# A change to a kernel

A Trainium2 kernel in raw Bass. Each change is traced through the code before it is run; then its result is given, and at the end why.

## The inputs

From the reference program:

~~~python
D_MODEL = 2048
BATCH = 1
SEQ = 256
DEPTH = 2
DEC_BATCH = 8
DEC_SEQ = 1
PAST_LEN = 1024
PAGE_SIZE = 128
N_A = DEPTH // 2
N_B = DEPTH - N_A
D_RNN = D_MODEL
N_RNN_HEADS = 8
RNN_BLOCK = D_RNN // N_RNN_HEADS
RG_CONV = 4
RG_C = 8.0
N_HEADS = 16
Q_LORA = 512
KV_LORA = 512
NOPE_DIM = 128
ROPE_DIM = 64
V_DIM = 128
ROPE_THETA = 10000.0
ATTN_SCALE = 1.0 / math.sqrt(NOPE_DIM + ROPE_DIM)
Q_BLOCK = 128
D_FF = 3 * D_MODEL
FFN_CONV = 3
EPS = 1e-6
kernel_name = "yoco_rglru_mla_convffn_step"
~~~

The reference program's inputs, by name, type and shape:

~~~text
x_prompt: float32 [1, 256, 2048]
x_sample: float32 [8, 1, 2048]
state_rglru_h: float32 [1, 8, 2048]
state_rglru_conv: float32 [1, 8, 3, 2048]
state_ffn_conv: float32 [2, 8, 2, 6144]
cache_kv_latent: float32 [80, 128, 512]
cache_k_rope: float32 [80, 128, 64]
page_table: int32 [8, 8]
norm_g: float32 [2, 4, 2048]
w_rg_in: float32 [1, 2048, 4096]
conv_rg_w: float32 [1, 4, 2048]
conv_rg_b: float32 [1, 2048]
w_rg_a: float32 [1, 8, 256, 256]
b_rg_a: float32 [1, 2048]
w_rg_i: float32 [1, 8, 256, 256]
b_rg_i: float32 [1, 2048]
rg_lambda: float32 [1, 2048]
w_rg_o: float32 [1, 2048, 2048]
kv_in_g: float32 [2048]
w_dkv: float32 [2048, 576]
kv_norm_g: float32 [512]
w_uk: float32 [512, 16, 128]
w_uv: float32 [512, 16, 128]
w_dq: float32 [1, 2048, 512]
q_norm_g: float32 [1, 512]
w_uq: float32 [1, 512, 16, 192]
w_mla_o: float32 [1, 2048, 2048]
w_ffn_g: float32 [2, 2048, 6144]
w_ffn_u: float32 [2, 2048, 6144]
ffn_conv_w: float32 [2, 3, 6144]
ffn_conv_b: float32 [2, 6144]
w_ffn_d: float32 [2, 6144, 2048]
~~~

## The kernel

This version passes the check below. Parts that the changes do not touch are left out, as marked.

~~~python
from contextlib import ExitStack
import concourse.bass as bass
from concourse import mybir
F32 = mybir.dt.float32
F32R = mybir.dt.float32r
I32 = mybir.dt.int32
ALU = mybir.AluOpType
ACT = mybir.ActivationFunctionType
AX = mybir.AxisListType
ds = bass.ds
P = 128
D = 2048
KT = D // P
S = 256
NB = 8
T = S + NB
# ... lines 17 to 20 left out
NOPE, ROPE, LORA = 128, 64, 512
LT = LORA // P
PAGES, PAGE = 8, 128
PHYS = (NB * PAGES * 5) // 4
KEYS = PAGES * PAGE + NB
# ... lines 26 to 39 left out
C_UK = C_UQ + 12
C_UV = C_UK + 8
C_MO = C_UV + 8
# ... lines 43 to 64 left out
PT_QN = PT_KVN + LT
PT_END = PT_QN + LT
PT_TILES = -(-PT_END // P)
K_ID = 0
# ... lines 69 to 99 left out
def build(nc, I, O):
    with ExitStack() as ctx:
        def sem(name):
            return ctx.enter_context(nc.semaphore(name))
        at = [16512]
        def sb(name, shape, dt, offset=None):
            size = 4
            for n in shape[1:]:
                size *= n
            if offset is None:
                offset = at[0]
                at[0] += -(-size // 32) * 32
            assert offset + size <= 229344, (name, offset + size)
            return nc.alloc_sbuf_tensor_at(name, list(shape), dt, offset=offset)
        x = sb("x", [P, KT, T], F32)
        raw = sb("raw", [P, RAW, 4, 256], F32)
        hi_at = at[0]
        hi = sb("hi", [P, SPLIT, 4, 256], F32R)
        lo_at = at[0]
        lo = sb("lo", [P, SPLIT, 4, 256], F32R)
        pt_at = at[0]
# ... lines 121 to 124 left out
        rf_at = at[0]
        rf = sb("rf", [P, T], F32)
        ssum_at = at[0]
# ... lines 128 to 134 left out
        rg_at = at[0]
        rg_tail = sb("rg_tail", [P, 3 + NB, KT], F32)
        h_tail = sb("h_tail", [P, 1 + NB, KT], F32)
        ff_at = at[0]
        ff_tail = sb("ff_tail", [P, 2 + NB, FT], F32)
        at[0] += ((96) - at[0]) % 128
        xn_at = at[0]
        xnh = sb("xnh", [P, KT, T], F32R)
        xnl_at = at[0]
        xnl = sb("xnl", [P, KT, T], F32R)
        h_at = at[0]
        hh = sb("hh", [P, KT, T], F32R)
        hl = sb("hl", [P, KT, T], F32R)
        f_at = at[0]
        f = sb("f", [P, KT, T], F32)
        free_at = at[0]
# ... lines 151 to 174 left out
        sq = sb("sq", [P, 2, T], F32, free_at + 6 * TILE2)
        gw_at = free_at + 7 * TILE2
        gw = sb("gw", [P, 2, 4, 256], F32, gw_at)
        cwr = sb("cwr", [P, RG_ROWS, 2], F32, ff_at + T * 4)
        gp = sb("gp", [P, 2, GATE_ROWS, 2], F32, ff_at + T * 4 + 256)
        gneg = sb("gneg", [P, 2, 2], F32, ff_at + T * 4 + 448)
        cT = sb("cT", [P, LT, T], F32, free_at)
        cTh = sb("cTh", [P, LT, T], F32R, free_at + 2 * TILE2)
        cTl = sb("cTl", [P, LT, T], F32R, free_at + 4 * TILE2)
        krT = sb("krT", [P, T], F32, free_at + 6 * TILE2)
        mla_at = free_at + 6 * TILE2 + T * 4
        cqh = sb("cqh", [P, LT, T], F32R, mla_at)
        cql = sb("cql", [P, LT, T], F32R, mla_at + 2 * TILE2)
        pre = sb("pre", [P, LT, T], F32, f_at)
        prk = sb("prk", [P, T], F32, f_at + 2 * TILE2)
        sqs = sb("sqs", [P, LT, T], F32, f_at + 3 * TILE2)
        preq = sb("preq", [P, LT, T], F32, f_at + 5 * TILE2)
        rot = sb("rot", [P, 2, T], F32, f_at + 7 * TILE2)
        qn = sb("qn", [P, H, T], F32, xn_at)
        qr = sb("qr", [P, H // 2, T], F32, xnl_at)
        mid_at = xnl_at + 4 * TILE2
        ukT = sb("ukT", [P, 8, LORA], F32, h_at + 16 * LORA * 2)
        qrow = sb("qrow", [P, LORA], F32, pt_at + 2208)
        qlat = sb("qlat", [P, LT, NB, 32], F32, mid_at)
        cnew = sb("cnew", [P, LORA], F32, mid_at + 4096)
        qrz = sb("qrz", [P, 2, NB, 32], F32, mid_at + 6144)
        ptab = sb("ptab", [1, NB * PAGES], I32, mid_at + 8192)
        olat = sb("olat", [P, LT, H + 4, NB], F32, rg_at)
        small_at = rg_at + 2560
        stats = sb("stats", [P, 16], F32, small_at)
        own_s = sb("own_s", [32, NB], F32, small_at + 64)
        gmax = sb("gmax", [32, 8], F32, small_at + 96)
        pmax = sb("pmax", [P, 1], F32, small_at + 128)
        nmax = sb("nmax", [P, 1], F32, small_at + 160)
# ... lines 209 to 226 stand in the diff
        pTs = sb("pTs", [P, 2, 3 * P], F32, pt_at)
        rows = sb("rows", [P, 4, 512], F32, h_at)
        yrows = sb("yrows", [P, 9, 512], F32, h_at)
        end_rows = sb("end_rows", [P, 2, 512], F32, xnl_at)
        x_last = sb("x_last", [P, NB, KT], F32, xnl_at + 4096)
        f_last = sb("f_last", [P, NB, KT], F32, xnl_at + 4096 + 512)
        spread = sb("spread", [NB, NB, KT], F32, xnl_at + 4096 + 1024)
        x_rows = sb("x_rows", [P, 9, 512], F32, free_at)
        acc = [ctx.enter_context(nc.psum_tensor(f"acc{n}", [P, 512], F32)) for n in range(4)]
        mis = [ctx.enter_context(nc.psum_tensor(f"mis{n}", [P, 512], F32)) for n in range(4)]
        YX_BANKS, YF_BANKS = (mis[0], mis[2]), (mis[1], acc[0], acc[1])
        pT_ps, o_ps = (mis[2], acc[1]), (acc[3], mis[3])
        ident = kc[:, K_ID:K_ID + P]
        cos_ = kc[:, K_COS:K_COS + T]
        sin_ = kc[:, K_SIN:K_SIN + T]
        mask = kc[:, K_MASK:K_MASK + P]
        swap = kc[:, K_SWAP:K_SWAP + P]
        s = Semaphores()
        s.hi_ready = sem("hi_ready")
        s.lo_ready = sem("lo_ready")
        s.chunk_used = sem("chunk_used")
# ... lines 248 to 308 left out
        s.q_zero = sem("q_zero")
# ... lines 310 to 313 left out
        s.sel_step = sem("sel_step")
        s.s_scored = sem("s_scored")
# ... lines 316 to 321 left out
        s.s_turned = sem("s_turned")
# ... lines 323 to 351 left out
        s.page_in = [[sem(f"page_in{n}_{g}") for g in range(PAGES)] for n in range(3)]
# ... lines 353 to 367 left out
        def latent_unit(tokens, dst):
            m = dst.shape[0]
            return [piece(cT[:, k, tokens], m, P * k, [dst[:, P * k:P * k + P]]) for k in range(LT)], [(m, 0, 512)]
        mid = [
# ... lines 372 to 380 left out
            ([piece(krT[0:ROPE, 0:P], P, 0, [O["p_kr"][0, 0:P, :]], ROPE),
              piece(krT[0:ROPE, P:S], P, ROPE, [O["p_kr"][0, P:S, :]], ROPE),
              piece(tail_rows(h_tail, slice(0, 1)), KT, P, joined(O["p_h"][0, :, :])),
              piece(krT[0:ROPE, S:T], NB, 2 * P, [O["s_kr"][:, 0, :]], ROPE)],
# ... lines 385 to 420 left out
            row_plan += [
                (base, I["state_ffn_conv"][l].rearrange("b k (j p) -> (b k j) p", p=P)),
                (base + 2 * NB * FT, I["ffn_conv_w"][l].rearrange("k (j p) -> (k j) p", p=P)),
                (base + (2 * NB + 3) * FT, I["ffn_conv_b"][l:l + 1].rearrange("a (j p) -> (a j) p", p=P)),
            ]
        row_pieces = []
        for base, src in row_plan:
            r = 0
            while r < src.shape[0]:
                t, q = divmod(base + r, P)
                m = min(src.shape[0] - r, P - q)
                row_pieces.append((q, t, src[r:r + m, :]))
                r += m
        NORM_TILE = PT_NORM // P
        PT_ORDER = (5, 0, 1, 2, 3, 4)
        row_pieces.sort(key=lambda piece: (piece[1] < NORM_TILE, piece[1]))
        norm_pieces = [piece for piece in row_pieces if piece[1] >= NORM_TILE]
        late_pieces = row_pieces[len(norm_pieces):]
        TURN_BANKS = (mis[2], mis[3], acc[0], acc[1])
# ... lines 440 to 445 stand in the diff
        def copied(engine, n):
            engine.wait_ge((s.pg_even, s.pg_odd)[n % 2], n // 2 + 1)
        @block.sync
        def _(sp):
            def chunk(c, src, dst=None, off=0, part=0):
                if part == 0 and c >= RAW:
                    sp.wait_ge(s.lo_ready, off + (c - RAW + 1))
                if part == 0 and C_UK <= c - RAW < C_UV:
                    sp.wait_ge(s.chunk_used, off + (c - RAW + 1))
                if part == 0 and C_UV <= c - RAW < C_MO:
                    sp.wait_ge(s.sv_done, (c - RAW - C_UV) // 2 + 1)
                dst = raw[:, c % RAW, :, :] if dst is None else dst
                sp.dma_start(dst, src).then_inc(s.raw_loaded[c % RAW], 16)
            def rows4(w, q, col, n=256):
                return w[512 * q:512 * q + 512, ds(col, n)].rearrange("(k p) n -> p k n", p=P)
            def stream(w, c0, col0, pairs):
                with sp.Fori(0, pairs // 2) as i:
                    for a in range(2):
                        for q in range(4):
# ... lines 465 to 501 left out
            for q in range(4):
                for e in range(2):
                    c = C_KR + q
                    chunk(c, rows4(I["w_dkv"], q, LORA, ROPE),
# ... lines 506 to 530 left out
            sp.wait_ge(s.chunk_used, C_UK)
# ... lines 532 to 534 left out
            for u in range(8):
                chunk(C_UV + u, rows4(I["w_uv"].rearrange("c h d -> c (h d)"), 0, 256 * u))
            sp.wait_ge(s.lq_done, 4)
            pages(1)
            sp.wait_ge(s.chunk_used, C_UV)
# ... lines 540 to 562 left out
        def _(pool):
# ... lines 564 to 624 left out
                    pool.tensor_tensor(sq_pair[:, :, :], tiles, tiles, ALU.mult).then_inc(s.sq_step, 1)
                    pool.wait_ge(s.sq_step, done + 2 * j)
                    pool.tensor_tensor(sq_sum[:, :, :], sq_sum[:, :, :], sq_pair[:, :, :], ALU.add)\
                        .then_inc(s.sq_step, 1)
            def ffn(l, cs0, cw0):
                with pool.Fori(0, SECTIONS) as sec:
                    with pool.Fori(0, 8) as i:
                        pool.wait_ge(s.conv_step, sec * 80 + i * 10 + cs0)
                        columns(cwf[:, :, :], PT_FF + l * FF_ROWS * FT, FF_ROWS, FT, sec * 16 + i * 2)\
                            .then_inc(s.cw_ready, 1)
                        g = G_FFN0 if l == 0 else G_FFN1
                        pool.wait_ge(s.acc_read, sec * 48 + i * 4 + (2 * g + 2))
                        pool.tensor_copy(ff_tail[:, :, ds(sec * 16 + i * 2, 2)].rearrange("p r k -> p k r"), gs[:, :, S - 2:T])\
                            .then_inc(s.tail_saved, 1)
            squares(0, G_RGO)
            ffn(0, CS_FFN0, 8)
            squares(1, G_DQ - KT // 2)
            pool.wait_ge(s.chunk_used, C_UQ)
            pool.dma_start(ptab[0:1, :], I["page_table"].rearrange("(a b) n -> a (b n)", a=1)).then_inc(s.ptab_in, 16)
            pool.memset(qlat[:, :, :, :], 0.0).then_inc(s.q_zero, 1)
# ... lines 645 to 650 stand in the diff
            pool.wait_ge(s.ptab_in, 16)
            pool.wait_ge(s.chunk_used, C_UK)
            for b in range(NB):
                numbers = page_numbers(mybir.EngineType.Pool, b)
                if b >= 3:
                    pool.wait_ge(s.s_out, b - 2)
                for g, page in enumerate(numbers):
                    pool.dma_start(kpage[:, b % 3, g, :], kcache[ds(page, 1), :, :].rearrange("a k c -> k (a c)"))\
                        .then_inc(s.key_in[b % 3][g // 4], 16)
            squares(2, G_MO)
            ffn(1, CS_FFN1, 32)
            pool.wait_ge(s.chunk_used, C_FFN1 + FFN_CHUNKS - 32)
            pool.tensor_copy(x_last[:, :, :], x[:, :, S:T].rearrange("p k b -> p b k")).then_inc(s.spread_set, 1)
            pool.tensor_copy(spread[:, :, :], ident[0:NB, 0:NB].rearrange("p (b a) -> p b a", a=1)
                             .to_broadcast([NB, NB, KT])).then_inc(s.spread_set, 1)
            squares(3, G_END - KT // 2)
            pool.wait_ge(s.shifted, 32)
        def latent_base(c):
            if c < C_DKV:
                return PT_NORM + 4 * KT + 4 * ((c - C_DQ) // 2)
# ... lines 671 to 682 left out
        def _(act):
            def split(c, off=0, e=None):
                act.wait_ge(s.raw_loaded[c % RAW], (off * 2) + loaded(c))
                if e is None and c >= SPLIT:
                    act.wait_ge(s.chunk_used, off + (c - SPLIT + 1))
                if e is not None and e >= AHEAD:
                    act.wait_ge(s.chunk_used, c - SPLIT - AHEAD + 1)
                n = split_width(c)
                act.activation(high_at(c, e)[:, :, 0:n], raw[:, c % RAW, :, 0:n], ACT.Copy).then_inc(s.hi_ready, 1)
            def split_by_rows(c, base, e=None):
                act.wait_ge(s.raw_loaded[c % RAW], loaded(c))
                whole = C_KR <= c < C_KR + 4
                if whole:
                    act.wait_ge(s.chunk_used, C_DQ + 8)
                elif e is None:
                    act.wait_ge(s.chunk_used, c - SPLIT - (4 if c >= C_KR + 4 and c < C_UQ else 0) + 1)
                elif e >= AHEAD:
                    act.wait_ge(s.chunk_used, c - SPLIT - AHEAD + 1)
                n = split_width(c)
                for k in range(4):
                    dst = kr_w[:, c - C_KR, k, :] if whole else high_at(c, e)[:, k, 0:n]
                    last = act.activation(dst, raw[:, c % RAW, k, 0:n], ACT.Copy,
                                          scale=PT[:, base + k:base + k + 1])
                last.then_inc(s.hi_ready, 1)
            def high_pair(src, done, tile):
                for m in range(2):
                    act.wait_ge(s.h_full, done + (m + 1))
                    act.activation(hh[:, ds(tile + m, 1), :], src[:, m:m + 1, :], ACT.Copy).then_inc(s.h_hi, 1)
# ... lines 711 to 718 left out
            def scaled(j):
                act.activation(f[:, j, :], f[:, j, :], ACT.Copy,
# ... lines 721 to 733 left out
            def block_ramp(n, base, xt, split_c, last=12):
# ... lines 735 to 738 left out
                for j in range(KT):
                    act.wait_ge(s.x_tile, xt + j + 1)
                    if base is None:
                        ins = act.activation(xnh[:, j, :], x[:, j, :], ACT.Copy)
                    else:
                        ins = act.activation(xnh[:, j, :], x[:, j, :], ACT.Copy, scale=PT[:, base + j:base + j + 1])
# ... lines 745 to 752 left out
            def params(n):
# ... lines 754 to 757 left out
                act.activation(PT[:, 512 * k:512 * k + w], bank[:, 0:w], ACT.Copy).then_inc(s.pt_ready, 1)
# ... lines 759 to 766 left out
            for j in range(KT):
# ... lines 768 to 770 left out
                act.activation(xnh[:, j, :], x[:, j, :], ACT.Copy, scale=PT[:, PT_NORM + j:PT_NORM + j + 1])\
# ... lines 772 to 904 left out
            norm(preq, sqs, LT)
            for c in range(C_DKV + 10, C_DKV + 12):
                split_by_rows(c, latent_base(c))
            root(N_CQ, LORA)
            for c in range(C_UQ, C_UQ + 3):
                split(c)
            act.wait_ge(s.c_step, LT)
            act.activation(cqh[:, :, :], preq[:, :, :], ACT.Copy).then_inc(s.c_hi, 1)
            split(C_UQ + 3)
            def rows_out(n):
# ... lines 915 to 917 left out
                for m, col, w in plan[n][1]:
                    last = act.activation(row_slot(n)[0:m, col:col + w], row_bank(n)[0:m, col:col + w], ACT.Copy)
                last.then_inc(s.out_rows, 1)
            for e in range(12):
                split(C_UQ + 4 + e)
                if e == 0:
                    act.wait_ge(s.acc_read, 2 * G_UQ)
                    norm(pre, sqs, LT)
                if e == 2:
                    root(N_C, LORA)
                if e == 6:
                    act.wait_ge(s.c_step, 2 * LT)
                    act.activation(cTh[:, :, :], cT[:, :, :], ACT.Copy).then_inc(s.c_hi, 1)
                if e in ROWS_AT:
                    rows_out(ROWS_AT[e])
            act.wait_ge(s.acc_read, 2 * G_UK)
            def query_rows(q):
                act.wait_ge(s.lq_done, q + 1)
                if q:
                    act.wait_ge(s.ql_turned, q)
                act.activation(qrow[:, :], mis[2][:, :], ACT.Copy).then_inc(s.lq_copied, 1)
            def latent_queries(q):
# ... lines 940 to 946 stand in the diff
                if u >= 4:
                    act.wait_ge(s.lq_done, (h - 8) // 4 + 1)
                act.activation(ukT[:, h % 8, :], mis[0][:, :], ACT.Copy).then_inc(s.uk_even, 1)
                if 1 <= u <= 4:
                    split(C_UK + 3 + u)
                if u >= 2:
                    (latent_queries if u % 2 else query_rows)((u - 2) // 2)
            act.wait_ge(s.cn_turned, 1)
            act.activation(cnew[0:NB, :], mis[0][0:NB, :], ACT.Copy).then_inc(s.cn_ready, 1)
            act.wait_ge(s.sh_done, 1)
            for e in range(2):
                rows_e = slice(ROPE * e, ROPE * e + ROPE)
                heads = qrz[rows_e, e, :, 0:H].rearrange("p b (g e) -> p b g e", e=2)
                turned = mis[1][rows_e, 0:NB * H // 2].rearrange("p (g b) -> p b g", b=NB)
                act.activation(heads[:, :, :, 1 - e], turned, ACT.Copy).then_inc(s.sh_ready, 1)
                act.activation(heads[:, :, :, e], qr[rows_e, :, S:T].rearrange("p g b -> p b g"), ACT.Copy)\
                    .then_inc(s.sh_ready, 1)
            query_rows(3)
# ... lines 965 to 975 stand in the diff
                act.activation(prob_s[:, 0:2 * P], mis[0][:, 0:2 * P], ACT.Exp, scale=ATTN_SCALE,
                               bias=nmax[:, 0:1], accum_out=psum2[:, 0:1]).then_inc(s.s_exp, 1)
                act.activation(prob_s[0:32, 2 * P:2 * P + NB], own_s[:, :], ACT.Exp, scale=ATTN_SCALE,
                               bias=nmax[0:32, 0:1], accum_out=psum2[0:32, 1:2]).then_inc(s.s_exp, 1)
            def sample_turned(b):
                act.wait_ge(s.s_turned, b + 1)
# ... lines 982 to 988 stand in the diff
                    sample_exp(b - 1)
                page_copy(b, 2)
                key_copy(b, 0)
                page_copy(b, 4)
                page_copy(b, 6)
                key_copy(b, 1)
                if b:
                    sample_turned(b - 1)
            sample_exp(NB - 1)
            act.wait_ge(s.s_scored, NB)
            split(C_UV)
            sample_turned(NB - 1)
            split(C_UV + 1)
            def exps(h):
                k = h % 2
                act.wait_ge(s.sm_step, 6 * h + 5)
                act.activation(sm[:, k, 0:P], sm[:, k, 0:P], ACT.Exp, scale=ATTN_SCALE,
                               bias=stats[:, 8 * k + 2:8 * k + 3],
                               accum_out=stats[:, 8 * k + 4:8 * k + 5]).then_inc(s.sm_exp, 1)
                act.activation(sm[:, k, P:3 * P], sm[:, k, P:3 * P], ACT.Exp, scale=ATTN_SCALE,
                               bias=stats[:, 8 * k + 3:8 * k + 4],
                               accum_out=stats[:, 8 * k + 5:8 * k + 6]).then_inc(s.sm_exp, 1)
            def heads_out(h):
                act.wait_ge(s.o_ps, h + 1)
                act.activation(hh[:, h, 0:S], o_ps[h % 2][:, 0:S], ACT.Copy).then_inc(s.o_hi, 1)
                if h % 2:
                    split(C_UV + 4 + h // 2)
            exps(0)
            act.wait_ge(s.sv_done, 4)
            act.activation(svals[:, :, :].rearrange("p q v -> p (q v)"), acc[1][:, :], ACT.Copy).then_inc(s.sv_copied, 1)
            split(C_UV + 2)
            split(C_UV + 3)
            for h in range(H):
# ... lines 1022 to 1028 left out
                act.activation(pTs[:, h % 2, :], pT_ps[h % 2][:, 0:3 * P], ACT.Copy).then_inc(s.pT_ready, 1)
                if h == 0:
                    act.wait_ge(s.sv_turned, 1)
                    act.activation(hh[:, :, S:T], acc[3][:, :].rearrange("p (h c) -> p h c", c=32)[:, :, 0:NB],
                                   ACT.Copy).then_inc(s.sv_hi, 1)
# ... lines 1034 to 1039 left out
            act.wait_ge(s.chunk_used, C_MO)
# ... lines 1041 to 1051 left out
            def x_out(n):
                act.wait_ge(s.x_turned, n + 1)
                act.activation(x_rows[:, n, :], YX_BANKS[n % 2][:, :], ACT.Copy).then_inc(s.x_copied, 1)
# ... lines 1055 to 1063 left out
            act.activation(f_last[:, :, :], f[:, :, S:T].rearrange("p k b -> p b k"), ACT.Copy).then_inc(s.f_scaled, 1)
# ... lines 1065 to 1067 left out
            act.activation(x_rows[:, 8, 0:P], acc[2][:, 0:P], ACT.Copy).then_inc(s.x_copied, 1)
        @block.vector
        def _(dve):
# ... lines 1071 to 1174 left out
            def conv_in(n):
                if n >= 2:
                    dve.wait_ge(s.chunk_used, C_RGX + 4 * n + 4)
                    dve.wait_ge(s.tail_saved, n - 1)
                else:
                    dve.wait_ge(s.chunk_used, C_RGX + 7 + n)
                banks = mis[0:2] if n == 0 else acc[2 * (n % 2):2 * (n % 2) + 2]
# ... lines 1182 to 1277 left out
            def gelu_pair(i, a, following=True):
# ... lines 1279 to 1283 left out
                dve.wait_ge(s.chunk_used, i * 8 + (C_RGY + 4 * a + 4))
                for m in range(2):
                    evac(dve.tensor_tensor(gs[:, m, :], acc[2 * a + m][:, 0:T], rx[:, :], ALU.mult))
# ... lines 1287 to 1307 left out
            def project(c0, g0):
                def column(i, a):
                    for c in range(4):
                        split(c0 + 4 + 4 * a + c, off=i * 8)
                    dve.wait_ge(s.chunk_used, i * 8 + (c0 + 4 * a + 4))
                    for m in range(2):
                        evac(dve.tensor_copy(f_tile(i * 4 + (2 * a + m)), acc[(2 * (g0 + a) + m) % 4][:, 0:T]))
# ... lines 1315 to 1318 left out
            def block_end(b, n_f, c_last, take, split_c):
# ... lines 1320 to 1331 left out
                dve.wait_ge(s.chunk_used, c_last + 1)
# ... lines 1333 to 1387 left out
            def section(l, c0, g0, h0, sec):
# ... lines 1389 to 1393 left out
                def up_out():
                    for m in range(2):
                        evac(dve.tensor_tensor(us[:, m, :], acc[acc_u + m][:, 0:T], rx[:, :], ALU.mult))
# ... lines 1397 to 1406 left out
                def pair(i, lead=True):
# ... lines 1408 to 1411 left out
                    dve.wait_ge(s.chunk_used, off + (c0 + 4))
                    gate_out(i, acc[acc_g:acc_g + 2])
# ... lines 1414 to 1419 left out
                    dve.wait_ge(s.chunk_used, off + (c0 + 8))
                    up_out()
                    product(i)
                if sec == 0:
                    dve.wait_ge(s.chunk_used, c0 + 8)
# ... lines 1425 to 1439 left out
                def column(i, a):
                    for c in range(4):
                        split(c0 + 68 + 4 * a + c, off=i * 8)
                    dve.wait_ge(s.chunk_used, i * 8 + (c0 + 64 + 4 * a + 4))
                    for m in range(2):
                        evac(take(i * 4 + (2 * a + m), acc[(2 * (g0 + a) + m) % 4][:, 0:T]))
# ... lines 1446 to 1454 left out
            def last_copy(g):
                return lambda m: dve.tensor_copy(f_tile(KT - 2 + m), acc[2 * (g % 2) + m][:, 0:T])
            def last_add(g):
                return lambda m: dve.tensor_tensor(f_tile(KT - 2 + m), acc[2 * (g % 2) + m][:, 0:T],
# ... lines 1459 to 1467 left out
            def copies(g, dst, c_last, scale=True, banks=None):
                dve.wait_ge(s.chunk_used, c_last + 1)
                for m in range(2):
                    src = (banks or acc[2 * (g % 2):2 * (g % 2) + 2])[m][:, 0:T]
# ... lines 1472 to 1481 left out
            dve.wait_ge(s.chunk_used, C_KR + 4)
# ... lines 1483 to 1486 left out
            for k in range(LT):
# ... lines 1488 to 1497 left out
            def latent_keys(n):
# ... lines 1499 to 1501 left out
                elif n == 2:
                    dve.tensor_tensor(rot[:, 0, :], prk[:, :], cos_, ALU.mult).then_inc(s.kr_step, 1)
                    dve.wait_ge(s.kr_rot, 1)
                    dve.tensor_tensor(krT[:, :], mis[2][:, 0:T], sin_, ALU.mult).then_inc(s.kr_step, 1)
                    dve.wait_ge(s.kr_step, 2)
                    dve.tensor_tensor(krT[:, :], krT[:, :], rot[:, 0, :], ALU.add).then_inc(s.kr_step, 1)
# ... lines 1508 to 1510 left out
                elif n == 7:
                    dve.wait_ge(s.c_hi, 2)
                    dve.tensor_tensor(cTl[:, :, :], cT[:, :, :], cTh[:, :, :].bitcast(F32), ALU.subtract)\
                        .then_inc(s.c_ready, 1)
                if n in (4, 5):
                    for k in range(2 * n - 8, 2 * n - 6):
                        dve.scalar_tensor_tensor(out=cT[:, k, :], in0=pre[:, k, :],
# ... lines 1518 to 1531 left out
                        copies(G_UQ + 3 * g4 + e, lambda m: qn[:, 4 * g4 + 2 * e + m, :], c, False)
                    else:
                        copies(G_UQ + 3 * g4 + e, lambda m: qr[:, 2 * g4 + m, :], c, False)
                    latent_keys(3 * g4 + e)
                    if e == 0 and g4:
                        rope(2 * g4 - 2)
                        rope(2 * g4 - 1)
            for u in range(8):
                h = 2 * u + 1
                dve.wait_ge(s.uk_turned, h + 1)
                if u >= 4:
                    dve.wait_ge(s.lq_done, (h - 9) // 4 + 1)
                dve.tensor_copy(ukT[:, h % 8, :], mis[1][:, :]).then_inc(s.uk_odd, 1)
                if u == 0:
                    rope(6)
                    rope(7)
                elif u <= 4:
                    split(C_UK + 3 + u)
                dve.wait_ge(s.chunk_used, C_UK + u + 1)
                for m in range(2):
# ... lines 1552 to 1558 stand in the diff
                    dve.wait_ge(s.s_step, 12 * b + n)
                def step(ins):
                    ins.then_inc(s.s_step, 1)
                dve.wait_ge(s.s_scored, b + 1)
                step(dve.tensor_tensor(own_s[:, :], mis[0][0:32, 2 * P:2 * P + NB],
                                       kc[0:32, K_OWN + NB * b:K_OWN + NB * b + NB], ALU.add))
                step(dve.tensor_reduce(pmax[:, :], mis[0][:, 0:2 * P], AX.X, ALU.max))
                after(1)
                step(dve.tensor_reduce(gmax[:, 4:5], own_s[:, :], AX.X, ALU.max))
                after(2)
                for j in range(4):
                    step(dve.tensor_copy(gmax[:, j:j + 1], pmax[32 * j:32 * j + 32, :]))
                after(7)
                step(dve.tensor_reduce(gmax[:, 5:6], gmax[:, 0:5], AX.X, ALU.max))
                after(8)
                for j in range(4):
                    step(dve.tensor_scalar(nmax[32 * j:32 * j + 32, :], gmax[:, 5:6], -ATTN_SCALE, None, ALU.mult))
            def sample_inverse(b):
                dve.wait_ge(s.s_sum, b + 1)
                dve.tensor_reduce(rsum[:, 1:2], mis[3][:, 0:2], AX.X, ALU.add).then_inc(s.s_inv, 1)
                dve.wait_ge(s.s_inv, 2 * b + 1)
                dve.reciprocal(rsum[:, 0:1], rsum[:, 1:2]).then_inc(s.s_inv, 1)
            def sample_scale(b):
                dve.wait_ge(s.s_out, b + 1)
                dve.wait_ge(s.s_inv, 2 * b + 2)
                dve.tensor_scalar(sout[:, :], mis[3][:, :], rsum[:, 0:1], None, ALU.mult).then_inc(s.s_norm, 1)
            def latent_out(b):
                dve.wait_ge(s.so_turned, b + 1)
                dve.tensor_copy(olat[:, :, 0:H, b:b + 1].rearrange("p c h b -> p c (h b)"),
                                mis[2][:, 0:LT * H].rearrange("p (c h) -> p c h", c=LT)).then_inc(s.ol_ready, 1)
            dve.tensor_reduce(sel[:, :], ident.rearrange("p (j h) -> p h j", h=32), AX.X, ALU.add)\
                .then_inc(s.sel_step, 1)
            dve.memset(psum2[:, :], 0.0).then_inc(s.sel_step, 1)
            dve.memset(olat[:, :, H:H + 4, :], 0.0).then_inc(s.sel_step, 1)
# ... lines 1593 to 1598 stand in the diff
                if b >= 2:
                    latent_out(b - 2)
                for g in range(1, PAGES, 2):
                    page_copy(b, g)
                if b:
                    sample_inverse(b - 1)
                    sample_scale(b - 1)
            sample_max(NB - 1)
            latent_out(NB - 2)
            dve.wait_ge(s.s_out, NB - 2)
            split(C_UV)
            sample_inverse(NB - 1)
            sample_scale(NB - 1)
            split(C_UV + 1)
            latent_out(NB - 1)
            def soft_a(h):
                k = h % 2
                sc = mis[k]
                dve.wait_ge(s.scored, h + 1)
                diag = sm[:, k, :].rearrange("p (b q) -> p b q", q=P)[:, 0:3:2, :]
# ... lines 1619 to 1629 left out
            def values(u):
                dve.wait_ge(s.chunk_used, C_UV + u + 1)
                if u >= 2:
                    dve.wait_ge(s.o_ps, 2 * (u - 1))
                dve.tensor_copy(Vs[:, u % 2, :, :].rearrange("p m n -> p (m n)"), acc[2 * ((G_UV + u) % 2)][:, :])\
                    .then_inc(s.acc_read, 2)
            def heads_out(h):
# ... lines 1637 to 1639 left out
                if h % 2:
                    split(C_UV + 4 + h // 2)
            soft_a(0)
            values(0)
            split(C_UV + 2)
            split(C_UV + 3)
            for h in range(H):
# ... lines 1647 to 1659 left out
                if h == 0:
                    dve.wait_ge(s.sv_hi, 1)
                    dve.tensor_tensor(hl[:, :, S:T], acc[3][:, :].rearrange("p (h c) -> p h c", c=32)[:, :, 0:NB],
# ... lines 1663 to 1682 left out
            dve.scalar_tensor_tensor(out=yrows[:, 8, 0:P], in0=acc[3][:, 0:P], scalar=rf_t[:, 3:4],
                                     in1=x_rows[:, 8, 0:P], op0=ALU.mult, op1=ALU.add).then_inc(s.y_step, 1)
        @block.tensor
        def _(pe):
# ... lines 1687 to 1690 left out
            def group(c, n, g, xh, xl, ready, g_off=0, c_off=0, tiles=2, between=None, banks=None, free=None, after=None,
                      early=None):
                banks = banks or acc[2 * (g % 2):2 * (g % 2) + 2]
# ... lines 1694 to 1700 left out
                for q in range(n):
# ... lines 1702 to 1714 left out
                    last.then_inc(s.chunk_used, 1)
                    if after:
                        after(q)
            def first_pair(c, g, xbase, ahead=True, after=None):
                banks = (mis[0:2], acc[2 * ((g + 1) % 2):2 * ((g + 1) % 2) + 2])
                pe.wait_ge(s.acc_read, 2 * g)
                for q in range(4):
                    for k in range(4):
                        kk = 4 * q + k
                        pe.wait_ge(s.xn_ready, xbase + kk + 1)
                        for a in range(2):
# ... lines 1726 to 1733 left out
                            if k == 3:
                                last.then_inc(s.chunk_used, 1)
                        if after:
                            after(kk)
            def last_group(c, g, ready):
                pe.wait_ge(s.acc_read, 2 * (g - 1))
                for m in range(2):
                    for q in range(4):
# ... lines 1742 to 1744 left out
                        for k in range(4):
                            kk = 4 * q + k
                            w = (slice(None), (c + q) % SPLIT, k, slice(m * P, m * P + P))
                            last = mm3(acc[2 * (g % 2) + m][:, 0:T], hi[w], lo[w], hh[:, kk, :], hl[:, kk, :],
                                       start=kk == 0, stop=kk == KT - 1)
                        if m:
                            last.then_inc(s.chunk_used, 1)
# ... lines 1752 to 1782 left out
            def turn_params(n):
# ... lines 1784 to 1791 left out
                for k in range(4 * g, min(4 * g + 4, PT_TILES)):
                    m = min(P, PT_END - P * k)
                    last = pe.transpose(bank[:, P * (k % 4):P * (k % 4) + m], ptrows[0:m, k, :], ident[0:m, 0:m])
                last.then_inc(s.turned, 1)
            def turn_x(j):
# ... lines 1797 to 1803 left out
                for t in range(2):
                    pe.transpose(bank[:, P * t:P * t + P], xrows[:, t, P * j:P * j + P], ident)
                pe.transpose(bank[:, S:T], xsrows[:, P * j:P * j + P], ident[0:NB, 0:NB]).then_inc(s.turned, 1)
# ... lines 1807 to 1879 left out
            for q in range(4):
# ... lines 1881 to 1886 left out
                last.then_inc(s.chunk_used, 1)
# ... lines 1888 to 1892 left out
            def turn_out(n):
                if n == 2:
                    pe.wait_ge(s.c_step, 2 * LT)
# ... lines 1896 to 1898 left out
                for t, m, col, w, _ in plan[n][0]:
                    last = pe.transpose(row_bank(n)[0:m, col:col + w], t, ident[0:w, 0:w])
# ... lines 1901 to 1932 left out
            def turn_queries(q):
# ... lines 1934 to 1936 left out
                for k in range(LT):
                    last = pe.transpose(mis[3][:, P * k:P * k + P], qrow[:, P * k:P * k + P], ident)
# ... lines 1939 to 1941 left out
            for u in range(8):
                c = C_UK + u
                pe.wait_ge(s.lo_ready, c + 1)
                for m in range(2):
                    if u >= 1:
                        pe.wait_ge((s.uk_even, s.uk_odd)[m], u)
                    for k in range(4):
                        last = pe.transpose(mis[m][:, P * k:P * k + P], raw[:, c % RAW, k, P * m:P * m + P], ident)
                    last.then_inc(s.uk_turned, 1)
                pe.wait_ge(s.acc_read, 2 * (G_UK + u - 1))
                for m in range(2):
                    for k in range(4):
                        w = (slice(None), c % SPLIT, k, slice(m * P, m * P + P))
                        last = mm3(acc[2 * ((G_UK + u) % 2) + m][:, 0:S], hi[w], lo[w], cTh[:, k, 0:S],
                                   cTl[:, k, 0:S], start=k == 0, stop=k == 3)
                last.then_inc(s.chunk_used, 1)
                if u == 0:
                    pe.wait_ge(s.acc_read, 2 * G_UK)
                    rotate(6)
                    rotate(7)
                elif u >= 2:
                    if u == 2:
                        pe.wait_ge(s.q_step, 24)
                    (turn_queries if u % 2 else query_rows)((u - 2) // 2)
            pe.wait_ge(s.uk_even, 8)
            query_rows(3)
            for k in range(LT):
                last = pe.transpose(mis[0][0:NB, P * k:P * k + P], cT[:, k, S:T], ident)
            last.then_inc(s.cn_turned, 1)
            for e in range(2):
                last = pe.matmul(mis[1][ROPE * e:ROPE * e + ROPE, 0:NB * H // 2],
                                 ident[:, ROPE * (1 - e):ROPE * (1 - e) + ROPE], qr[:, :, S:T], start=True, stop=True)
            last.then_inc(s.sh_done, 1)
            turn_queries(3)
# ... lines 1976 to 1982 stand in the diff
                    n = PAGES * b + g
                    pe.wait_ge(s.page_in[b % 3][g], 16 * (b // 3 + 1))
                    if n >= 3:
                        copied(pe, n - 3)
                    for k in range(LT):
                        last = pe.transpose(acc[n % 3][:, P * k:P * k + P], page_rows(b, g)[:, P * k:P * k + P], ident)
                    last.then_inc(s.pg_turned, 1)
                if b or r:
                    pe.wait_ge(s.kr_copied, 2 * b + r)
# ... lines 1992 to 1998 stand in the diff
                copied(pe, PAGES * b + 4 * r + 2)
                copied(pe, PAGES * b + 4 * r + 3)
# ... lines 2001 to 2024 stand in the diff
                for r in range(2):
                    for j in range(4):
                        pe.matmul(mis[3][32 * j:32 * j + 32, :], probT[:, r, 32 * j:32 * j + 32],
                                  page_rows(b, 4 * r + j), start=r == 0, stop=False)
                for j in range(4):
                    part = slice(P * j, P * j + P)
                    last = pe.matmul(mis[3][32 * j:32 * j + 32, part], probT_own[:, :], cnew[:, part], start=False,
                                     stop=True)
                last.then_inc(s.s_out, 1)
            def combine(b):
                pe.wait_ge(s.s_norm, b + 1)
                if b:
                    pe.wait_ge(s.ol_ready, b)
                for k in range(LT):
                    last = pe.matmul(mis[2][:, H * k:H * k + H], sout[:, P * k:P * k + P], sel[:, 0:H], start=True,
                                     stop=True)
                last.then_inc(s.so_turned, 1)
            for b in range(NB):
                turn_round(b, 0)
                turn_round(b, 1)
                if b:
                    turn_probs(b - 1)
                else:
                    pe.wait_ge(s.ql_ready, 4)
                score_round(b, 0)
# ... lines 2050 to 2056 stand in the diff
                c, g = C_UV + u, G_UV + u
                pe.wait_ge(s.lo_ready, c + 1)
                pe.wait_ge(s.acc_read, 2 * (g - 1))
                for m in range(2):
                    for k in range(4):
                        keys = slice(m * P, m * P + P)
                        ah, al = cTh[:, k, keys], cTl[:, k, keys]
                        out = acc[2 * (g % 2)][:, 256 * m:256 * m + 256]
                        last = mm3(out, ah, al, hi[:, c % SPLIT, k, :], lo[:, c % SPLIT, k, :], k == 0, k == 3)
                last.then_inc(s.chunk_used, 1)
            def scores(h):
                out = mis[h % 2]
                half = slice(ROPE * (h % 2), ROPE * (h % 2) + ROPE)
                for q in range(2):
                    o = out[:, P * q:P * q + P * (q + 1)]
                    pe.matmul(o, qn[:, h, P * q:P * q + P], kn[:, h, 0:P * (q + 1)], start=True, stop=False)
                    last = pe.matmul(o, qr[half, h // 2, P * q:P * q + P], krT[half, 0:P * (q + 1)],
                                     start=False, stop=True)
                last.then_inc(s.scored, 1)
            def output(h):
# ... lines 2077 to 2087 left out
            def sample_values():
                pe.wait_ge(s.ol_ready, NB)
                for q in range(4):
                    for u in range(2 * q, 2 * q + 2):
                        pe.wait_ge(s.raw_loaded[(C_UV + u) % RAW], loaded(C_UV + u))
                    for k in range(LT):
                        for j in range(4):
                            h = 4 * q + j
                            w = raw[:, (C_UV + h // 2) % RAW, k, P * (h % 2):P * (h % 2) + P]
                            last = pe.matmul(acc[1][32 * j:32 * j + 32, P * q:P * q + P],
                                             olat[:, k, h:h + 4, :].rearrange("p h b -> p (h b)"), w,
                                             start=k == 0, stop=k == LT - 1)
                    last.then_inc(s.sv_done, 1)
            def turn_sample_values():
                pe.wait_ge(s.sv_copied, 1)
                for q in range(4):
                    last = pe.transpose(acc[3][:, P * q:P * q + P], svals[:, q, :], ident)
# ... lines 2105 to 2111 left out
            for h in range(H):
# ... lines 2113 to 2119 left out
                for b in range(3):
                    last = pe.transpose(pT_ps[h % 2][:, P * b:P * b + P], sm[:, h % 2, P * b:P * b + P], ident)
# ... lines 2122 to 2135 left out
            def turn_x_rows(n):
# ... lines 2137 to 2141 left out
                for k in range(4):
                    last = pe.transpose(YX_BANKS[n % 2][:, P * k:P * k + P], x[:, 4 * g + k, t * P:(t + 1) * P], ident)
                last.then_inc(s.x_turned, 1)
            def turn_f_rows(n):
# ... lines 2146 to 2151 left out
                for k in range(4):
                    last = pe.transpose(YF_BANKS[n % 3][:, P * k:P * k + P], f[:, 4 * g + k, t * P:(t + 1) * P], ident)
# ... lines 2154 to 2171 left out
            pe.transpose(acc[2][:, 0:P], x_last[:, :, :].rearrange("p b k -> p (b k)"), ident).then_inc(s.x_turned, 1)
# ... lines 2173 to 2175 left out
            pe.transpose(acc[3][:, 0:P], f_last[:, :, :].rearrange("p b k -> p (b k)"), ident).then_inc(s.y_turned, 1)
# ... lines 2177 to 2180 left out
_OUTS = {"y_p": (1, S, D), "y_s": (NB, 1, D), "p_h": (1, 1, D), "s_h": (1, NB, D), "p_rgc": (1, 1, 3, D),
         "s_rgc": (1, NB, 3, D), "p_ffc": (2, 1, 2, FF), "s_ffc": (2, NB, 2, FF), "p_kv": (1, S, LORA),
         "s_kv": (NB, 1, LORA), "p_kr": (1, S, ROPE), "s_kr": (NB, 1, ROPE)}
def shape_constants():
# ... lines 2185 to 2189 left out
    pos = np.concatenate([np.arange(S), np.full(NB, PAGES * PAGE)]).astype(np.float32)
# ... lines 2191 to 2217 left out
~~~

## The check

Each version is built for the chip and then run in the instruction-level simulator with its race detector on. The run must end, and the outputs must be finite and agree with the reference within bounds. A version can fail by a data race, a semaphore race, a deadlock, NaN or inf, wrong values, a read of memory that it has not written, or a refusal by the build. The simulator fills memory that was never written with NaN and refuses most reads of bytes that still belong to an earlier tile.

## Change 1, to the kernel above

~~~diff
--- before.py
+++ after.py
@@ -209,18 +209,20 @@
         psum2 = sb("psum2", [P, 2], F32, small_at + 192)
         rsum = sb("rsum", [P, 2], F32, small_at + 224)
         sel = sb("sel", [P, 32], F32, small_at + 256)
-        same = sb("same", [P, 4, 32], F32, pt_at + 4256)
+        same = sb("same", [P, 4, 32], F32, pt_at + 4384)
         svals = sb("svals", [P, 4, P], F32, mid_at)
         kn = sb("kn", [P, H, S], F32, f_at)
         cpage_h = sb("cpage_h", [P, 2, PAGES, LORA], F32, h_at)
-        cpage_l = sb("cpage_l", [P, PAGES, LORA], F32, lo_at)
-        ctp = sb("ctp", [P, PAGES, LT, P], F32, hi_at)
+        ctp = sb("ctp", [P, PAGES - 1, LT, P], F32, hi_at)
+        ctp_own = sb("ctp_own", [P, LT, P + NB], F32, hi_at + (PAGES - 1) * LORA * 4)
+        own_at = lo_at + LT * NB * 4
+        cpage_l = sb("cpage_l", [P, PAGES, LORA], F32, own_at)
         kpage = sb("kpage", [P, 3, PAGES, ROPE], F32, mla_at)
-        krp = sb("krp", [P, 2, 2, P], F32, mla_at + 6144)
-        prob_s = sb("prob_s", [P, 2 * P + NB], F32, pt_at)
-        probT = sb("probT", [P, 2, P], F32, pt_at + 1056)
-        probT_own = sb("probT_own", [P, 32], F32, pt_at + 2080)
-        sout = sb("sout", [P, LORA], F32, pt_at + 2208)
+        krp = sb("krp", [P, 4 * P + NB], F32, mla_at + 6144)
+        prob_s = sb("prob_s", [P, 2 * P + NB], F32, pt_at + 128)
+        probT = sb("probT", [P, 2, P], F32, pt_at + 1184)
+        probT_own = sb("probT_own", [P, 32], F32, pt_at + 2208)
+        sout = sb("sout", [P, LORA], F32, pt_at + 2336)
         assert (4256 + 512) // 4 <= PT_FF + FF_ROWS * FT
         Vs = sb("Vs", [P, 2, 2, 256], F32, mla_at)
         sm = sb("sm", [P, 2, 3 * P], F32, mla_at + 4096)
@@ -440,6 +442,8 @@
         def page_rows(b, g):
             n = b % 3
             return cpage_l[:, g, :] if n == 2 else cpage_h[:, n, g, :]
+        def page_turned(g):
+            return ctp_own[:, :, 0:P] if g == 4 else ctp[:, g - (g > 4), :, :]
         def page_numbers(engine_type, b):
             return nc.values_load_multi_w_load_instructions(
                 ptab[0:1, PAGES * b:PAGES * b + PAGES], engines=[engine_type], min_val=0, max_val=PHYS - 1)[1]
@@ -645,6 +649,7 @@
             pool.memset(qrz[:, :, :, :], 0.0).then_inc(s.q_zero, 1)
             pool.memset(cnew[:, :], 0.0).then_inc(s.q_zero, 1)
             pool.memset(probT_own[:, :], 0.0).then_inc(s.q_zero, 1)
+            pool.memset(prob_s[:, 2 * P:2 * P + NB], 0.0).then_inc(s.q_zero, 1)
             for n in range(len(mid)):
                 send(pool, n)
             kcache = I["cache_k_rope"]
@@ -940,7 +945,7 @@
                 act.wait_ge(s.ql_turned, q + 1)
                 src = mis[3][:, :].rearrange("p (c j b) -> p c b j", c=LT, j=4)
                 act.activation(qlat[:, :, :, 4 * q:4 * q + 4], src[:, :, 32 - NB:32, :], ACT.Copy).then_inc(s.ql_ready, 1)
-            act.wait_ge(s.q_zero, 4)
+            act.wait_ge(s.q_zero, 5)
             for u in range(8):
                 h = 2 * u
                 act.wait_ge(s.uk_turned, h + 1)
@@ -965,11 +970,11 @@
             latent_queries(3)
             def page_copy(b, g):
                 act.wait_ge(s.pg_turned, PAGES * b + g + 1)
-                act.activation(ctp[:, g, :, :].rearrange("p c k -> p (c k)"), acc[(PAGES * b + g) % 3][:, :],
+                act.activation(page_turned(g), acc[(PAGES * b + g) % 3][:, :].rearrange("p (c k) -> p c k", c=LT),
                                ACT.Copy).then_inc(s.pg_even, 1)
             def key_copy(b, r):
                 act.wait_ge(s.kr_turned, 2 * b + r + 1)
-                act.activation(krp[:, r, :, :].rearrange("p e k -> p (e k)"), acc[3][:, 0:2 * P], ACT.Copy)\
+                act.activation(krp[:, 2 * P * r:2 * P * r + 2 * P], acc[3][:, 0:2 * P], ACT.Copy)\
                     .then_inc(s.kr_copied, 1)
             def sample_exp(b):
                 act.wait_ge(s.s_step, 12 * (b + 1))
@@ -982,7 +987,7 @@
                 act.activation(probT[:, :, :].rearrange("p r k -> p (r k)"), mis[1][:, 0:2 * P], ACT.Copy)\
                     .then_inc(s.s_pT, 1)
                 act.activation(probT_own[0:NB, :], mis[1][0:NB, 2 * P:2 * P + 32], ACT.Copy).then_inc(s.s_pT, 1)
-            act.wait_ge(s.sel_step, 7)
+            act.wait_ge(s.sel_step, 9)
             for b in range(NB):
                 page_copy(b, 0)
                 if b:
@@ -1552,7 +1557,7 @@
                     evac(dve.tensor_copy(kn[:, 2 * u + m, :], acc[2 * ((G_UK + u) % 2) + m][:, 0:S]))
             def page_copy(b, g):
                 dve.wait_ge(s.pg_turned, PAGES * b + g + 1)
-                dve.tensor_copy(ctp[:, g, :, :].rearrange("p c k -> p (c k)"), acc[(PAGES * b + g) % 3][:, :])\
+                dve.tensor_copy(page_turned(g), acc[(PAGES * b + g) % 3][:, :].rearrange("p (c k) -> p c k", c=LT))\
                     .then_inc(s.pg_odd, 1)
             def sample_max(b):
                 def after(n):
@@ -1593,6 +1598,9 @@
             dve.wait_ge(s.sel_step, 1)
             for j in range(4):
                 dve.tensor_copy(same[:, j, :], sel[:, :]).then_inc(s.sel_step, 1)
+            dve.wait_ge(s.chunk_used, C_UV)
+            dve.tensor_copy(ctp_own[:, :, P:P + NB], cT[:, :, S:T]).then_inc(s.sel_step, 1)
+            dve.tensor_copy(krp[:, 4 * P:4 * P + NB], krT[:, S:T]).then_inc(s.sel_step, 1)
             for b in range(NB):
                 if b:
                     sample_max(b - 1)
@@ -1976,7 +1984,7 @@
             pe.wait_ge(s.acc_read, 2 * G_UV)
             pe.wait_ge(s.sh_ready, 4)
             pe.wait_ge(s.cn_ready, 1)
-            pe.wait_ge(s.sel_step, 7)
+            pe.wait_ge(s.sel_step, 9)
             def turn_round(b, r):
                 for j in range(4):
                     g = 4 * r + j
@@ -1992,7 +2000,8 @@
                 pe.wait_ge(s.key_in[b % 3][r], 64 * (b // 3 + 1))
                 for e in range(2):
                     g = 4 * r + 2 * e
-                    last = pe.transpose(acc[3][:, P * e:P * e + P],
+                    at = P * (e ^ r)
+                    last = pe.transpose(acc[3][:, at:at + P],
                                         kpage[:, b % 3, g:g + 2, :].rearrange("p g d -> p (g d)"), ident)
                 last.then_inc(s.kr_turned, 1)
             def score_round(b, r):
@@ -2001,24 +2010,24 @@
                 pe.wait_ge(s.kr_copied, 2 * b + r + 1)
                 for k in range(LT):
                     for j in range(4):
-                        pe.matmul(mis[0][32 * j:32 * j + 32, P * r:P * r + P], qlat[:, k, b, :],
-                                  ctp[:, 4 * r + j, k, :], start=k == 0, stop=False)
+                        n = P + NB if r and j == 0 else P
+                        keys = ctp_own[:, k, :] if n > P else page_turned(4 * r + j)[:, k, :]
+                        pe.matmul(mis[0][32 * j:32 * j + 32, P * r:P * r + n], qlat[:, k, b, :], keys,
+                                  start=k == 0, stop=False)
                 for j in range(4):
-                    pe.matmul(mis[0][32 * j:32 * j + 32, P * r:P * r + P], qrz[:, j % 2, b, :],
-                              krp[:, r, j // 2, :], start=False, stop=True)
-            def score_own(b):
-                out = mis[0][0:32, 2 * P:2 * P + NB]
-                for k in range(LT):
-                    pe.matmul(out, qlat[:, k, b, :], cT[:, k, S:T], start=k == 0, stop=False)
-                pe.matmul(out, qrz[:, 0, b, :], krT[:, S:T], start=False, stop=True).then_inc(s.s_scored, 1)
+                    n = P + NB if r and j == 0 else P
+                    at = 2 * P * r + P * ((j // 2) ^ r)
+                    last = pe.matmul(mis[0][32 * j:32 * j + 32, P * r:P * r + n], qrz[:, j % 2, b, :],
+                                     krp[:, at:at + n], start=False, stop=True)
+                if r:
+                    last.then_inc(s.s_scored, 1)
             def turn_probs(b):
                 pe.wait_ge(s.s_exp, 2 * b + 2)
                 pe.matmul(mis[3][:, 0:2], same[:, :, :].rearrange("p j h -> p (j h)"), psum2[:, :], start=True,
                           stop=True).then_inc(s.s_sum, 1)
                 for r in range(2):
                     pe.transpose(mis[1][:, P * r:P * r + P], prob_s[:, P * r:P * r + P], ident)
-                pe.transpose(mis[1][0:NB, 2 * P:2 * P + 32], prob_s[0:32, 2 * P:2 * P + NB], ident[0:32, 0:32])\
-                    .then_inc(s.s_turned, 1)
+                pe.transpose(mis[1][0:NB, 2 * P:3 * P], prob_s[:, 2 * P:2 * P + NB], ident).then_inc(s.s_turned, 1)
             def attend(b):
                 pe.wait_ge(s.s_pT, 2 * b + 2)
                 pe.wait_ge(s.s_inv, 2 * b + 1)
@@ -2050,7 +2059,6 @@
                 if b:
                     attend(b - 1)
                 score_round(b, 1)
-                score_own(b)
                 if b:
                     combine(b - 1)
             def value_pair(u):
~~~

### Trace

1. Inventory, in diff order.
   - Allocation: `same` moves from pt_at+4256 to +4384. `ctp` shrinks to 7 pages and `ctp_own` [P,4,136] follows it. `cpage_l` starts at lo_at+128. `krp` becomes flat, 520 words. `prob_s`, `probT`, `probT_own` and `sout` each move up 128 bytes.
   - Helper `page_turned(g)`.
   - Pool: one more memset, on `prob_s[:, 256:264]`, so `q_zero` reaches 5.
   - ACT: wait `q_zero` 5, new targets for `page_copy` and `key_copy`, wait `sel_step` 9.
   - DVE: `page_copy` target; two new copies after a wait on `chunk_used` C_UV.
   - PE: `sel_step` 9, key transposes placed at `P * (e ^ r)`, `score_own` folded into `score_round(b, 1)`, and a 128-row transpose of the own probabilities into mis[1].

2. Bytes in hi and lo. `ctp` is 7*2048 = 14336. `ctp_own` is 4*136*4 = 2176, so it ends at hi_at+16512. `SPLIT` is not printed; the 128-byte shift fits SPLIT = 4, where each array is 16384 bytes. Then `ctp_own` uses lo_at..+128, and `cpage_l` runs from lo_at+128 to pt_at+128. `prob_s` starts exactly there. No overlap among these.

3. Bytes from pt_at: `prob_s` 128..1184, `probT` 1184..2208, `probT_own` 2208..2336, `sout` 2336..4384, `same` 4384..4896. The unchanged assert covers only 4768, so is column 1224 still below the layer-1 parameters? Each FFN layer holds (16+3+1)*48 = 960 columns. `PT_ORDER` has six groups of 512 columns, so PT_END is above 2560. The norm rows at the end need columns too, and PT_FF is likely near 550 or higher. The live layer-1 section then starts above 1500. That clears 1224.

4. `qrow` stays at 2208..4256 and now covers `probT_own`. Pool zeroes `probT_own`, ACT passes `act.wait_ge(s.q_zero, 5)`, then `query_rows` writes `qrow` over it. Rows 8..127 of `probT_own` therefore hold query values at the first `attend(0)`. Does that matter? Rows 0..7 are rewritten by `act.activation(probT_own[0:NB, :], ...)`, and PE waits `s_pT` 2b+2. Rows 8..127 multiply rows 8..127 of `cnew`, which Pool set to 0.0 and whose only later writer is `cnew[0:NB, :]`. The values are finite, so their contribution is exactly zero. These bytes have been written, and this is raw allocation at fixed offsets rather than a pool slot with an owner. Pool to ACT is ordered by `q_zero`; ACT to PE by `lq_copied` or `s_pT`. Harmless, though clearly fragile.

5. Page mapping: g = 0..3 give ctp 0..3, g = 4 gives `ctp_own[:, :, 0:P]`, and 5, 6, 7 give ctp 4, 5, 6. Every page has its own place. Both copies use [P,4,128] views on each side, legal fp32 PSUM reads into SBUF.

6. The new DVE copies. `chunk_used` at C_UV comes after the last UK matmuls, the last readers of hi and lo. So `ctp_own[:, :, 128:136]` overwrites nothing live, the 32 bytes at lo_at+96 included. Is `cT` complete when DVE reads it? ACT waited `c_step` 2*LT before `c_hi`, DVE waited `c_hi` 2, and cT has no later writer printed. For `krT`, the PE output transposes read it in the UQ phase. Their exact wait sits in left-out lines, but those readers need the final value and come before the `chunk_used` increments DVE waits for. Count: 1+1+1+4+2 = 9, matching both waits. DVE has already evacuated UK through `acc_read`, so PE can supply C_UV without `sel_step`: no cycle.

7. Key layout. r = 0 puts e = 0, 1 at acc[3] columns 0, 128, then krp 0, 128; the scores read at P*(j//2). With r = 1, e = 0 lands at 128 and e = 1 at 0, then krp 384 and 256. Scores for j = 0 read 256+128*(0^1) = 384, for j = 2 read 256. Correct. j = 0 takes 136 columns, 384..519, where 512..519 are the own keys. It uses `qrz[:, 0, ...]`, the same operand as the removed matmul. `krp` ends at mla_at+6144+2080 = 8224, inside the 8448 bytes that `cqh` and `cql` already span.

8. Scores for b = 0, middle b and b = 7: r = 1, j = 0 writes mis[0][0:32, 128:264], within one bank. `start` at k = 0 clears quadrant-0 bits after r = 0 has finished all its sums, and r = 0 does not accumulate again. The extra eight columns accumulate k = 0..3 and then the rope matmul, the same sum as before. Does `s_scored` cover j = 0? It hangs on j = 3, and the Trainium skill's tensor engine page states that matmuls complete in program order. The count is one per sample, 8 at the end. `score_own` carried no waits. Before the next mis[0] write, `turn_probs(b-1)` waits `s_exp` 2b, after DVE's reads and ACT's.

9. Reuse of `ctp_own`: the copy for sample b+1 needs `pg_turned` of a transpose issued after `score_round(b, 1)`, so the reads are finished. At the end, ACT waits `s_scored` 8 before `split(C_UV)` writes hi. DVE's lo split follows `sample_max(7)`, which waits `s_scored` 8, so the 128 spilled bytes are free; `s_out` 6 covers sample 5's `cpage_l`.

10. `cpage_l` at pt_at..+128: its old contents are early parameter columns. `pages(2)` is in left-out lines, but the printed `sp.wait_ge(s.chunk_used, C_UV)` follows `pages(1)`. The later `pTs` write at pt_at comes after PE has passed `attend(5)`.

11. Own probabilities: ACT writes rows 0..31; rows 32..127 of columns 256..263 are zero from Pool, bytes 1152..1184, untouched by `qrow` and `cpage_l`. The transpose gives [8,128] at mis[1] columns 256..383, one bank. ACT reads only 256..287. The next write waits `s_exp` 2b+2, issued after `sample_turned(b-1)`. The Pool memset is ordered to PE through ACT.

12. Weighing: no certain fault is found. The riskiest new access is `probT_own` under `qrow`, closed by `pool.memset(cnew[:, :], 0.0)` with only `cnew[0:NB, :]` rewritten. Left-out aliases around pt_at and the `pages` waits leave some risk. The forecast is that the version should pass.

Verdict before the run: it passes the check (chance of passing: 85 in 100).

### Result

The version read memory that it had not written, or went out of bounds.

~~~text
RuntimeError: Attempt to read data for sbuf tensor probT_own_140 (id: 97) accessed memory that's potentially conflicting with
  - qrow_115 (line 113, 
~~~

## Trying a fix

Step 4 names the overlap behind this refusal: probT_own, moved to pt_at + 2208, lies under qrow, which stayed there; its zero products do not excuse reading qrow's bytes. The message is cut within its qrow_115 entry. qrow must start at 2336, and the assert cover 4384 + 512.

~~~diff
--- before.py
+++ after.py
@@ -195,5 +195,5 @@
         mid_at = xnl_at + 4 * TILE2
         ukT = sb("ukT", [P, 8, LORA], F32, h_at + 16 * LORA * 2)
-        qrow = sb("qrow", [P, LORA], F32, pt_at + 2208)
+        qrow = sb("qrow", [P, LORA], F32, pt_at + 2336)
         qlat = sb("qlat", [P, LT, NB, 32], F32, mid_at)
         cnew = sb("cnew", [P, LORA], F32, mid_at + 4096)
@@ -224,5 +224,5 @@
         probT_own = sb("probT_own", [P, 32], F32, pt_at + 2208)
         sout = sb("sout", [P, LORA], F32, pt_at + 2336)
-        assert (4256 + 512) // 4 <= PT_FF + FF_ROWS * FT
+        assert (4384 + 512) // 4 <= PT_FF + FF_ROWS * FT
         Vs = sb("Vs", [P, 2, 2, 256], F32, mla_at)
         sm = sb("sm", [P, 2, 3 * P], F32, mla_at + 4096)
~~~

With qrow at 2336..4384, probT_own at 2208..2336 keeps the zeros of Pool until ACT rewrites rows 0 to 7. qrow again coincides with sout and ends where same begins, as before the change. No count moves. The corrected assert needs 1224 columns, likely met. The run stopped at the first attend, so a fault in later samples, around cpage_l at pt_at, could still be hidden; that risk is small. Chance of passing: 88 in 100.

The patched version passed the check.

The run confirms that the move of `qrow` cures the fault: `probT_own` keeps its zeros, and nothing of the change is given up. It was not run on a chip. The new assert held when built, though no run tried that hunk alone and the cure does not rest on it. "The run stopped at the first attend" is inferred from the code; the printed part of the message names no instruction.

## Why change 1 failed

The deciding rule comes from the check's statement and the message: most reads are refused when their bytes still belong to another tensor, as this one was. Before the change `probT_own` ended at 2208, where `qrow` began, so the zeros from Pool in its partitions 8 to 127 survived. Overlap alone is not refused: `sout` shares its bytes with `qrow` in both passing versions, and it is written whole before it is read.

By the code, a chip would not be harmed: the stale values are finite, they multiply rows of `cnew` that hold zero, and the accesses are ordered. No chip run shows this.

The trace in hindsight. Step 4 found the exact overlap and dismissed it: "These bytes have been written, and this is raw allocation at fixed offsets rather than a pool slot with an owner." It assumed that ownership is tracked only for pool slots, but every `sb` call here names a tensor. `qrow` written over all partitions, `probT_own[0:NB, :]` rewritten and `probT_own[:, :]` read were all printed, and they decide the case on every schedule. The zero product that closed the step answers for the value, not for the checker.

Step 12 repeated the error by calling `pool.memset(cnew[:, :], 0.0)` the closing line. It protects the result and gives `probT_own` no bytes.

Step 3 rested on estimates ("near 550", "above 1500") of constants not printed. The assert of the patched version has since borne out its conclusion that column 1224 is clear. Step 2 fitted `SPLIT`. Neither bears on this failure.

To carry over. When hand-placed SBUF tensors are shifted, compare each new byte range with every tensor placed in the same region, above all those left unshifted. Where a range is overlaid and only partly rewritten, check that later reads under its name stay within the bytes rewritten under that name, even if the others would be multiplied by zero.
